# A change to a kernel

A Trainium2 kernel in Tile for eight cores. Each change is traced through the code before it is run; then its result is given, and at the end why.

## The reference

~~~python
import jax, jax.numpy as jnp
from jax import lax
import numpy as np
D_MODEL = 1024
BATCH = 1
SEQ = 512
DEPTH = 2
N_MIXERS = 2
N_A = (DEPTH + 1) // 2
N_B = DEPTH // 2
HG_EXPAND = 128
HG_HEADS = D_MODEL // 128
HG_FDIM = HG_HEADS * HG_EXPAND
HG_VDIM = D_MODEL // HG_HEADS
HG_CHUNK = 64
FOX_HEAD_DIM = 64
FOX_HEADS = D_MODEL // FOX_HEAD_DIM
FOX_BLOCK = 128
D_FF = 4 * D_MODEL
N_MOD = 6
EPS = 1e-6
kernel_name = "hybrid_hgrn2_fox_adaln_block"
def rmsnorm(x, w):
    xf = x.astype(jnp.float32)
    y = xf * lax.rsqrt(jnp.mean(xf * xf, axis=-1, keepdims=True) + EPS)
    return (y * w.astype(jnp.float32)).astype(x.dtype)
def modulate(x, w, shift, scale):
    return rmsnorm(x, w) * (1 + scale[:, None, :]) + shift[:, None, :]
def hgrn2_mixer(h, w_in, w_out, lb, gn_w):
    B, S, _ = h.shape
    H, dk, dv, C = HG_HEADS, HG_EXPAND, HG_VDIM, HG_CHUNK
    N = S // C
    proj = h @ w_in
    q, fz, i, g = jnp.split(proj, [HG_FDIM, 2 * HG_FDIM, 2 * HG_FDIM + D_MODEL], axis=-1)
    q = jax.nn.silu(q.astype(jnp.float32))
    lbf = lb.astype(jnp.float32)
    logf = jnp.logaddexp(jnp.log(lbf), jnp.log1p(-lbf) + jax.nn.log_sigmoid(fz.astype(jnp.float32)))
    k = -jnp.expm1(logf)
    v = i.astype(jnp.float32)
    def to_chunks(t, d):
        return t.reshape(B, N, C, H, d).transpose(1, 0, 3, 2, 4)
    qc, kc, gc, vc = to_chunks(q, dk), to_chunks(k, dk), to_chunks(logf, dk), to_chunks(v, dv)
    causal = jnp.tril(jnp.ones((C, C), dtype=bool))
    def step(state, inp):
        qb, kb, gb, vb = inp
        G = jnp.cumsum(gb, axis=2)
        diff = G[:, :, :, None, :] - G[:, :, None, :, :]
        decay = jnp.exp(jnp.where(causal[:, :, None], diff, -jnp.inf))
        A = jnp.einsum('bhtk,bhsk,bhtsk->bhts', qb, kb, decay)
        o = jnp.einsum('bhts,bhsv->bhtv', A, vb) + jnp.einsum('bhtk,bhkv->bhtv', qb * jnp.exp(G), state)
        G_last = G[:, :, -1:, :]
        new_state = jnp.exp(G_last[:, :, 0, :])[..., None] * state + \
            jnp.einsum('bhsk,bhsv->bhkv', kb * jnp.exp(G_last - G), vb)
        return new_state, o
    state0 = jnp.zeros((B, H, dk, dv), jnp.float32)
    _, o = lax.scan(step, state0, (qc, kc, gc, vc))
    o = o.transpose(1, 0, 3, 2, 4).reshape(B, S, H, dv)
    o = rmsnorm(o, gn_w).reshape(B, S, D_MODEL)
    o = (o * jax.nn.silu(g.astype(jnp.float32))).astype(h.dtype)
    return o @ w_out
def fox_mixer(h, w_in, b_f, qn_w, kn_w, w_out):
    B, S, _ = h.shape
    H, dh, blk = FOX_HEADS, FOX_HEAD_DIM, FOX_BLOCK
    proj = h @ w_in
    q, k, v, g, fz = jnp.split(proj, [D_MODEL, 2 * D_MODEL, 3 * D_MODEL, 4 * D_MODEL], axis=-1)
    q = rmsnorm(q.reshape(B, S, H, dh), qn_w).transpose(0, 2, 1, 3)
    k = rmsnorm(k.reshape(B, S, H, dh), kn_w).transpose(0, 2, 1, 3)
    v = v.reshape(B, S, H, dh).transpose(0, 2, 1, 3)
    logf = jax.nn.log_sigmoid(fz.astype(jnp.float32) + b_f.astype(jnp.float32))
    F = jnp.cumsum(logf, axis=1).transpose(0, 2, 1)
    scale = 1.0 / np.sqrt(dh)
    kpos = jnp.arange(S)
    def block(bi):
        start = bi * blk
        qb = lax.dynamic_slice_in_dim(q, start, blk, axis=2)
        Fq = lax.dynamic_slice_in_dim(F, start, blk, axis=2)
        s = jnp.einsum('bhqd,bhkd->bhqk', qb, k).astype(jnp.float32) * scale
        s = s + (Fq[..., :, None] - F[..., None, :])
        qpos = start + jnp.arange(blk)
        s = jnp.where(kpos[None, :] <= qpos[:, None], s, -jnp.inf)
        p = jax.nn.softmax(s, axis=-1)
        return jnp.einsum('bhqk,bhkd->bhqd', p.astype(v.dtype), v)
    o = lax.map(block, jnp.arange(S // blk))
    o = o.transpose(1, 0, 3, 2, 4).reshape(B, S, D_MODEL)
    o = o * jax.nn.sigmoid(g)
    return o @ w_out
def sqrelu_mlp(h, w1, w2):
    a = jax.nn.relu(h @ w1)
    return (a * a) @ w2
def setup_float32(seed: int = 0) -> dict:
    key = jax.random.key(0)
    ks = jax.random.split(key, 20)
    D, F = D_MODEL, HG_FDIM
    nrm = jax.random.normal
    return {
        "x": nrm(ks[0], (BATCH, SEQ, D), jnp.float32),
        "c": nrm(ks[1], (BATCH, D), jnp.float32),
        "w_mod": nrm(ks[2], (DEPTH, D, N_MOD * D), jnp.float32) * (0.5 * D ** -0.5),
        "b_mod": nrm(ks[3], (DEPTH, N_MOD * D), jnp.float32) * 0.02,
        "norm1_w": 1.0 + 0.05 * nrm(ks[4], (DEPTH, D), jnp.float32),
        "norm2_w": 1.0 + 0.05 * nrm(ks[5], (DEPTH, D), jnp.float32),
        "hg_w_in": nrm(ks[6], (N_A, D, 2 * F + 2 * D), jnp.float32) * D ** -0.5,
        "hg_w_out": nrm(ks[7], (N_A, D, D), jnp.float32) * D ** -0.5,
        "hg_lb": 0.5 * nrm(ks[8], (DEPTH + 1, F), jnp.float32),
        "hg_gn_w": 1.0 + 0.05 * nrm(ks[9], (N_A, HG_VDIM), jnp.float32),
        "fox_w_in": nrm(ks[10], (N_B, D, 4 * D + FOX_HEADS), jnp.float32) * D ** -0.5,
        "fox_b_f": jax.random.uniform(ks[11], (N_B, FOX_HEADS), jnp.float32, 1.0, 4.0),
        "fox_qn_w": 1.0 + 0.05 * nrm(ks[12], (N_B, FOX_HEAD_DIM), jnp.float32),
        "fox_kn_w": 1.0 + 0.05 * nrm(ks[13], (N_B, FOX_HEAD_DIM), jnp.float32),
        "fox_w_out": nrm(ks[14], (N_B, D, D), jnp.float32) * D ** -0.5,
        "mlp_w1": nrm(ks[15], (DEPTH, D, D_FF), jnp.float32) * D ** -0.5,
        "mlp_w2": nrm(ks[16], (DEPTH, D_FF, D), jnp.float32) * D_FF ** -0.5,
        "final_w": 1.0 + 0.05 * nrm(ks[17], (D,), jnp.float32),
    }
def reference_float32(x, c, w_mod, b_mod, norm1_w, norm2_w, hg_w_in, hg_w_out, hg_lb, hg_gn_w,
              fox_w_in, fox_b_f, fox_qn_w, fox_kn_w, fox_w_out, mlp_w1, mlp_w2, final_w):
    lb_all = jnp.cumsum(jax.nn.softmax(hg_lb.astype(jnp.float32), axis=0), axis=0)
    c_act = jax.nn.silu(c)
    for i in range(DEPTH):
        mod = c_act @ w_mod[i] + b_mod[i]
        sh1, sc1, g1, sh2, sc2, g2 = jnp.split(mod, N_MOD, axis=-1)
        h = modulate(x, norm1_w[i], sh1, sc1)
        j = i // N_MIXERS
        if i % N_MIXERS == 0:
            y = hgrn2_mixer(h, hg_w_in[j], hg_w_out[j], lb_all[i], hg_gn_w[j])
        else:
            y = fox_mixer(h, fox_w_in[j], fox_b_f[j], fox_qn_w[j], fox_kn_w[j], fox_w_out[j])
        x = x + g1[:, None, :] * y
        h = modulate(x, norm2_w[i], sh2, sc2)
        x = x + g2[:, None, :] * sqrelu_mlp(h, mlp_w1[i], mlp_w2[i])
    return rmsnorm(x, final_w)
_drawn_inputs = setup_float32
def setup_float32(seed=0):
    import zlib
    import numpy as np
    out = dict(_drawn_inputs(seed))
    spreads = {}
    factors = {'norm1_w': 3.949,
     'hg_lb': 8.0,
     'hg_gn_w': 4.854,
     'fox_qn_w': 21.494,
     'fox_kn_w': 8.0,
     'norm2_w': 4.5}
    for name, (base, spread) in spreads.items():
        noise = np.random.default_rng([zlib.crc32(name.encode()), seed]).standard_normal(out[name].shape)
        drawn = base * np.exp(spread * noise) if base else spread * noise
        out[name] = __import__('jax').numpy.asarray(drawn.astype(out[name].dtype))
    for name, factor in factors.items():
        out[name] = (out[name] * factor).astype(out[name].dtype)
    return out
def setup_inputs():
    return {k: jnp.asarray(v).astype(jnp.bfloat16) for k, v in setup_float32(0).items()}
def reference(**inputs):
    out = reference_float32(**{k: v.astype(jnp.float32) for k, v in inputs.items()})
    return jax.tree.map(lambda v: v.astype(jnp.bfloat16), out)
~~~

## The kernel

This version passes the check below. Parts that the changes do not touch are left out, as marked.

~~~python
import numpy as np
import concourse.bass as bass
from concourse import mybir
AF = mybir.ActivationFunctionType
ALU = mybir.AluOpType
AX = mybir.AxisListType
BF = mybir.dt.bfloat16
F32 = mybir.dt.float32
G = [list(range(8))]
R8 = ("core_a", "core_b", "hbm")
EPS = 1e-6
D, S = 1024, 512
NH = 2
N = S // NH
NB = N // 128
# ... lines 16 to 56 left out
def _body(tc, nc, ins, outs, cp, wk, pp):
    import ml_dtypes
    C = _consts()
    V, SC, PE, PL = nc.vector, nc.scalar, nc.tensor, nc.gpsimd
    ctr = [0]
    def nm(p):
        ctr[0] += 1
        return f"{p}_{ctr[0]}"
    def sb(shape, dt=F32, name="t"):
        return cp.tile(shape, dt, name=nm(name))
    def wt(shape, dt=F32, tag="t", bufs=2):
        return wk.tile(shape, dt, name=nm(tag), tag=tag, bufs=bufs)
# ... lines 69 to 74 left out
    def psa():
# ... lines 76 to 78 left out
    def pso():
        return ps("o", 2)
    def warm(n, alloc=psf):
        p = alloc()
        for _ in range(n):
            PE.matmul(p[:], lhsT=onesb[:, 0:128], rhs=onesb[:], start=True, stop=True)
    early = np.concatenate([C["eye"], C["masks"]], 1).astype(ml_dtypes.bfloat16)
    late = np.concatenate([C["causal"], C["bd"], C["sel"], C["tri"]], 1).astype(ml_dtypes.bfloat16)
# ... lines 87 to 91 left out
    def gate(ap):
# ... lines 93 to 102 left out
    wmod = [sb([128, 6144], BF, "wmod") for _ in range(2)]
# ... lines 104 to 125 left out
    nf = sb([128, S], BF, "nf")
    AT = sb([128, 4, 128], BF, "AT")
    PL.memset(AT[:], 0.0)
    hbrow, mbrow0, mbrow1, fbrow = (sb([128, n], BF, "brow") for n in (512, 512, 512, 514))
    PL.memset(hbrow[:], 0.0)
    splts = [sb([128, NB, 128], BF, "spl") for _ in range(NH)]
    th = sb([128, 1], F32, "cth")
    SC.activation(th[:], c_col[:], AF.Tanh, scale=0.5)
    ch = sb([128, 1], F32, "ch")
    V.tensor_scalar(ch[:], th[:], 0.5, 0.5, op0=ALU.mult, op1=ALU.add)
    cact = sb([128, 1], BF, "cact")
    V.tensor_mul(cact[:], ch[:], c_col[:])
    p = pso()
# ... lines 139 to 149 left out
    def open_exchanges(which, tiles, views=()):
        if "cm" in coll:
            coll["cm"].__exit__(None, None, None)
        if which is None:
            return
        coll["dst"] = {k: t[:] for k, t in tiles.items()}
        n = len(tiles)
        if views:
            for k, f in views.items():
                coll["dst"][k] = f(tiles)
        coll["cm"] = tc.collective(replica_groups=G, shared_outs=[t[:] for t in tiles.values()], sems=len(coll["dst"]), stream="x")
        coll["cc"] = coll["cm"].__enter__()
        coll["sem"] = dict(zip(coll["dst"], coll["cc"].sems))
    def send(key, src, a2a=False):
        cc, dst, sem = coll["cc"], coll["dst"][key], coll["sem"][key]
        if a2a:
            inc = cc.remote_dma_broadcast_einops(dst, src, remote_sem=sem, rearrange="R p S f -> S p R f")
        else:
            inc = cc.remote_dma_broadcast_einops(dst, src, remote_sem=sem, repeat="R p f -> S p R f")
        cc.wait_inc(sem, inc, acquire=[dst])
        return dst
    def big(tag):
        return wt([128, 8, N], BF, tag, 4)
    def small():
        return wt([128, 8, NB], F32, "sse", 12)
    open_exchanges("start", {
        "xT": xT, "xss": sb([128, 8, 4], F32, "xsse"), "mod0a": sb([128, 8, 16], F32, "mevery"),
        "mod0b": sb([128, 8, 32], F32, "mevery"), "o0": big("exA"), "o1": big("exA"), "x0": big("exA"), "x1": big("exA"),
        "t0": small(), "t1": small(), "mod1": sb([128, 8, 48], F32, "mevery")})
    send("xT", xb[:])
# ... lines 180 to 184 left out
    xsse = send("xss", xss[:])
    mod = [sb([128, 48], F32, "mod") for _ in range(2)]
    pmod_tile = [None]
    def mod_mm(l, a, b, p=None):
        o_ = a
        if p is None:
# ... lines 191 to 201 left out
    def mod_recv(l, a, b, every):
        msum = sb([128, b - a], F32, "msum")
        V.tensor_reduce(msum[:], every.rearrange("p r f -> p f r"), axis=AX.X, op=ALU.add)
        V.tensor_add(mod[l][:, a:b], msum[:], bmod[l][:, a:b])
    mev = send("mod0a", mod_out(mod_mm(0, 0, 16)))
# ... lines 207 to 210 left out
    gate(hw[0:1, 0, 128:129])
    load_hw(1)
    gate(hw[0:1, 0, 384:385])
    load_hw(3)
    gate(hw[0:1, 0, 256:257])
# ... lines 216 to 227 left out
    w2 = [sb([128, 4, 1024], BF, "w2") for _ in range(2)]
# ... lines 229 to 233 left out
    fo = sb([128, 8, 128], BF, "fo")
    ld(cst2[:], late_d[:, :])
    ld(bfbc[:], ins["fox_b_f"][0:1, :].to_broadcast([128, 2]))
    ld(fo[:], ins["fox_w_out"][0].rearrange("(k p) c -> p k c", p=128))
# ... lines 238 to 249 left out
    V.tensor_reduce(lbm[:], lcol[:], axis=AX.X, op=ALU.max, negate=True)
    lbe = sb([128, 3], F32, "lbe")
    lbs = sb([128, 1], F32, "lbs")
    SC.activation(lbe[:], lcol[:], AF.Exp, bias=lbm[:], accum_out=lbs[:])
# ... lines 254 to 258 left out
    V.tensor_scalar(oml[:], lb[:], -1.0, 1.0, op0=ALU.mult, op1=ALU.add)
    fb = sb([128, 1], F32, "fb")
    V.tensor_scalar(fb[:], oml[:], 0.5, None, op0=ALU.mult)
# ... lines 262 to 264 left out
    V.tensor_scalar(ka[:], oml[:], 0.25, None, op0=ALU.mult)
    kb = sb([128, 1], F32, "kb")
    V.tensor_scalar(kb[:], oml[:], -0.25, None, op0=ALU.mult)
    warm(7, pso)
    def own(dst, src, k):
        tmp = sb([128, k, 8], F32, "owntmp")
        V.tensor_mul(tmp[:], src.rearrange("p (m k) -> p m k", k=8), oneh[:].unsqueeze(1).to_broadcast([128, k, 8]))
        V.tensor_reduce(dst, tmp[:], axis=AX.X, op=ALU.add)
# ... lines 273 to 281 left out
    def stats_0(sse, nb=NB):
        ss = wt([128, nb], F32, f"ss{nb}")
        V.tensor_reduce(ss[:], sse.rearrange("p r b -> p b r"), axis=AX.X, op=ALU.add)
        var = wt([128, nb], F32, f"var{nb}")
        V.tensor_scalar(var[:], ss[:], 1.0 / D, EPS, op0=ALU.mult, op1=ALU.add)
# ... lines 287 to 296 left out
    def stats_act(sse, nb=NB, split=True):
        ss = wt([128, nb], F32, f"ss{nb}")
        V.tensor_reduce(ss[:], sse.rearrange("p r b -> p b r"), axis=AX.X, op=ALU.add)
        lv = wt([128, nb], F32, f"var{nb}")
        SC.activation(lv[:], ss[:], AF.Ln, bias=epscol[:], scale=1.0 / D)
        r = wt([128, nb], F32, f"rs{nb}")
        SC.activation(r[:], lv[:], AF.Exp, scale=-0.5)
        sd = wt([128, nb], BF, f"sd{nb}")
        SC.activation(sd[:], lv[:], AF.Exp, scale=0.5)
        return r, sd, split_cols(r[:], nb) if split else None
    def stats_b(a, nb=NB, alloc=pss, act=True, rb=True):
        r, sd, hl = a
        p = alloc() if nb == 2 else pso()
        p2 = p[:, 256:512] if nb == 2 else pso()[:]
# ... lines 311 to 314 left out
        std_row = wt([128, nb * 128], BF, f"std_row{nb}", 1 if nb == 4 else 2)
        if act:
            V.tensor_copy(std_row[:], p[:, 0:nb * 128])
# ... lines 318 to 320 left out
        return dict(r=r[:], std_row=std_row, r_bc=r_bc, p=p, p2=p2)
# ... lines 322 to 331 left out
    for k in range(8):
        if k % 4 == 3:
            SC.activation(xT[:, k, :], xT[:, k, :], AF.Copy, scale=A1[:, k:k + 1])
        else:
            V.tensor_scalar(xT[:, k, :], xT[:, k, :], A1[:, k:k + 1], None, op0=ALU.mult)
# ... lines 337 to 339 left out
    def bias_cols(sh, w, chunks, ncol, rows=True, alloc=pss):
        p = alloc()
# ... lines 342 to 345 left out
        if not rows:
            bf = sb([128, 4], F32, "bcolf")
            if alloc is not pss:
# ... lines 349 to 351 left out
        bc = sb([128, 5], BF, "bcol")
        lo, hi = chunks[0], min(chunks[-1] + 1, 4)
        V.tensor_copy(bc[:, lo:hi], p[:, lo:hi])
        if chunks[-1] == 4:
            V.tensor_copy(bc[0:ncol - 512, 4:5], p[0:ncol - 512, 4:5])
        return bc
    def bias_rows(bc, r, chunks, ncol, act=False):
        p = pss()
        for m in chunks:
            if m < 4:
                PE.matmul(p[:, m * 128:(m + 1) * 128], lhsT=bc[:, m:m + 1].to_broadcast([128, 128]), rhs=identb, start=True, stop=True)
# ... lines 363 to 367 left out
        if chunks[-1] == 4:
            mw = ncol - 512
            p = psf()
            PE.matmul(p[0:1, 0:mw], lhsT=bc[0:mw, 4:5], rhs=identb[0:mw, 0:mw], start=True, stop=True)
            SC.activation(r[0:1, 512:ncol], p[0:1, 0:mw], AF.Copy)
    def mm8(p, w, c0, cn, xa):
        for k in range(8):
            PE.matmul(p, lhsT=w[:, k, c0:c0 + cn], rhs=xa[:, k, :], start=(k == 0), stop=False)
    def r1(p, c0, cn, brow, std_row):
        PE.matmul(p, lhsT=brow[:, c0:c0 + cn], rhs=std_row[:], start=False, stop=True)
    def mm8_tok(p, w, c0, cn, xa, b):
        for k in range(8):
            PE.matmul(p, lhsT=xa[:, k, b * 128:(b + 1) * 128], rhs=w[:, k, c0:c0 + cn], start=(k == 0), stop=False)
    def r1_tok(p, c0, cn, brow, std_row, b):
        PE.matmul(p, lhsT=std_row[:, b * 128:(b + 1) * 128], rhs=brow[:, c0:c0 + cn], start=False, stop=True)
    xa = xT
    pf = psb()
    def pfk(*ks):
        for k in ks:
            PE.matmul(pf[:], lhsT=hw[:, k, 0:128], rhs=xa[:, k, :], start=(k == 0), stop=False)
# ... lines 388 to 391 left out
    r_bc, std_row, r = st["r_bc"], st["std_row"], st["r"]
    bias_rows(bc0, hbrow, [0, 1], 512)
    pq = psb()
    def pqk(*ks):
        for k in ks:
            PE.matmul(pq[:], lhsT=hw[:, k, 128:256], rhs=xa[:, k, :], start=(k == 0), stop=False)
    pqk(0, 1, 2, 3)
    r1(pf[:], 0, 128, hbrow, std_row)
    zf = sb([128, S], F32, "zf4")
    for h in range(NH):
        sl = slice(h * N, (h + 1) * N)
        V.tensor_mul(zf[:, sl], pf[:, sl], r_bc[:, sl])
        SC.activation(zf[:, sl], zf[:, sl], AF.Tanh, scale=0.5)
# ... lines 405 to 407 left out
    r1(pq[:], 128, 128, hbrow, std_row)
    T = sb([128, S], F32, "T4")
    V.tensor_scalar(T[:], zf[:], fb[:], fa[:], op0=ALU.mult, op1=ALU.add)
    KLs = [wt([128, S], BF, "KL4", 8)]
    SC.activation(KLs[0][:], zf[:], AF.Identity, bias=ka[:], scale=kb[:])
# ... lines 413 to 436 left out
    SC.activation(tq[:], zq[:], AF.Tanh, scale=0.5)
# ... lines 438 to 441 left out
    for i in range(2):
        pv = psa()
        for b in range(2 * i, 2 * i + 2):
            mm8_tok(pv[:, (b % 2) * 128:(b % 2 + 1) * 128], hw, 384, 128, xa, b)
            r1_tok(pv[:, (b % 2) * 128:(b % 2 + 1) * 128], 384, 128, hbrow, std_row, b)
        pvs.append(pv)
    QR = wt([128, S], BF, "QR4", 3)
    V.scalar_tensor_tensor(QR[:], tq[:], 1.0, zq[:], op0=ALU.add, op1=ALU.mult)
    q2 = wt([128, S], BF, "QR4", 3)
    V.tensor_mul(q2[:], QR[:], T[:])
    pa = [psb() for _ in range(2)]
    pmod = mod_mm(0, 16, 48)
    pcol = pmod_tile[0][:, 64:75]
    PE.matmul(pcol, lhsT=rows2[:], rhs=identb[0:11, 0:11], start=True, stop=True)
# ... lines 456 to 462 left out
    p67 = pso()
    pg = psf()
    def pgk(k):
        PE.matmul(pg[:], lhsT=hw[:, k, 256:384], rhs=xa[:, k, :], start=(k == 0), stop=False)
# ... lines 467 to 485 left out
    PL.tensor_scalar(q3[:], bl(QR, 3), tot[:, 2:3], None, op0=ALU.mult)
    k0 = sb([128, 128], BF, "k0")
    PL.tensor_scalar(k0[:], bl(KL, 0), tot[:, 1:2], None, op0=ALU.mult)
    px = pso()
    for i in range(2):
        PE.matmul(bl(px, i), lhsT=bl(KL, 2 * i), rhs=bl(QR, 2 * i + 1), start=True, stop=True)
# ... lines 492 to 497 left out
    def put_v(b):
        SC.activation(v[:, b, :], pvs[b // 2][:, (b % 2) * 128:(b % 2 + 1) * 128], AF.Copy, scale=r[:, b:b + 1])
# ... lines 500 to 506 left out
    zg = sb([128, S], BF, "zg4")
# ... lines 508 to 512 left out
    def fine_sum(i):
        with nc.allow_low_precision(reason="one level is nonzero per entry"):
            V.tensor_reduce(a32[:, 2 * i:2 * i + 2, :], am[:, 2 * i:2 * i + 2, :, :].rearrange("p b l t -> p b t l"), axis=AX.X, op=ALU.add)
# ... lines 516 to 519 left out
    def gate_z(h):
        V.tensor_mul(half(zg, h), half(pg, h), half(r_bc, h))
        SC.activation(half(tg, h), half(zg, h), AF.Tanh, scale=0.5)
    po = [None] * NH
    o = [None] * NH
    def out_blocks(h):
        po[h] = pso()
        for b in range(2):
# ... lines 528 to 533 left out
            for i, (l_, r_) in enumerate(mm):
# ... lines 535 to 538 left out
    def out_stat(sq):
# ... lines 540 to 543 left out
        V.tensor_scalar(ms[:], pm[:, 0:NB], 1.0 / 128.0, EPS, op0=ALU.mult, op1=ALU.add)
# ... lines 545 to 547 left out
    def out_bc(rso):
        hl = split_cols(rso[:], NB)
        pb = psa()
        bcast_cols(pb, hl, NB)
        return pb
    def out_send(h, pb):
        gg = wt([128, N], F32, "gg")
        V.scalar_tensor_tensor(gg[:], pb[:, 0:N], gnh[:], half(gatet, h), op0=ALU.mult, op1=ALU.mult)
        o2 = wt([128, N], BF, "o2")
        V.tensor_mul(o2[:], po[h][:, 0:N], gg[:])
        o[h] = send(f"o{h}", o2[:])
    def gate_t(h):
        V.scalar_tensor_tensor(half(gatet, h), half(tg, h), 1.0, half(zg, h), op0=ALU.add, op1=ALU.mult)
# ... lines 561 to 565 left out
    ph = psa()
    for i, kk in enumerate((k0[:], bl(KL, 1))):
        for j, qq in enumerate((bl(QR, 2), q3[:])):
# ... lines 569 to 578 left out
    r1(pg[:], 256, 128, hbrow, std_row)
    mev = send("mod0b", mine0)
# ... lines 581 to 590 left out
    V.tensor_scalar(gnh[:], cols2[:, 8:9], 0.5, None, op0=ALU.mult)
# ... lines 592 to 600 left out
    modo = [sb([128, 6], F32, "modo") for _ in range(2)]
    Aown = {}
    def make_A(l, i, w):
        t = sb([128, 1], F32, "Aown")
        V.tensor_scalar(t[:], modo[l][:, 3 * i + 1:3 * i + 2], 1.0, None, op0=ALU.add)
        V.tensor_mul(t[:], t[:], w)
        Aown[l, i] = t
    own(modo[0][:], mod[0][:], 6)
    make_A(0, 1, own_nw[:, 2:3])
    kncol = cols2[:, 10:11]
    fw = wt([128, 8, 514], BF, "xf", 1)
# ... lines 612 to 615 left out
    def load_fw(i):
        sec = (0, 1, 3, 2)[i]
        gate(fw[0:1, 0, i * 128:i * 128 + 1])
        ld(fw[:, :, i * 128:(i + 1) * 128], fwd[:, :, bass.ds(pid_sp * 128 + sec * 1024, 128)])
# ... lines 620 to 623 left out
    xres = {h: xown[:, h * N:(h + 1) * N] for h in range(NH)}
    xe, sse, gr2s, recvs, r2s = {}, {}, {}, {}, {}
    def sumsq(x, h, alloc=pss):
        nb = 1 if h in ("q0", "q1") else NB
        if alloc is not pss:
# ... lines 629 to 632 left out
        p = alloc()
        for b in range(nb):
            PE.matmul(p[:, b:b + 1], lhsT=sq[:, b * 128:(b + 1) * 128], rhs=onesb[:, 0:1], start=True, stop=True)
        ssp = wt([128, nb], F32, f"ssp{nb}")
        V.tensor_copy(ssp[:], p[:, 0:nb])
        sse[h] = send(f"t{h}", ssp[:])
    def send_x(h, A, alloc=pss, act=False):
        x = xres[h]
        xa = wt([128, N], BF, "xa")
        if act:
            SC.activation(xa[:], x, AF.Copy, scale=A)
        else:
            V.tensor_scalar(xa[:], x, A, None, op0=ALU.mult)
        xe[h] = send(f"x{h}", xa[:])
        if act:
            yield
        yield from sumsq(x, h, alloc)
    def send_final(h):
        x = xa = xres[h]
        n = 128 if h in ("q0", "q1") else N
        yield
        p = pso()
        for b in range(n // 128):
            PE.matmul(p[:, b * 128:(b + 1) * 128], lhsT=xa[:, b * 128:(b + 1) * 128], rhs=diagfw, start=True, stop=True)
        xt = wt([128, n], BF, "xt" if n == N else "xtq")
        V.tensor_copy(xt[:], p[:, 0:n])
        xe[h] = send(f"x{h}", xt[:])
# ... lines 660 to 666 stand in the diff
        yield
        xn = wt([128, N], F32, "xn", 2)
        V.scalar_tensor_tensor(xn[:], p[:, 0:N], g, xres[h], op0=ALU.mult, op1=ALU.add)
        xres[h] = xn[:]
        yield from send_x(h, A, act=act)
    def mlpsum(h, A, alloc=pss):
        p = pso()
        n = 128 if h in ("q0", "q1") else N
        for k in range(8):
            PE.matmul(p[:, 0:n], lhsT=identb, rhs=recvs[h][:, k, :], start=(k == 0), stop=(k == 7))
        if alloc is not pss:
            yield
        y = wt([128, n], F32, "tf")
        V.tensor_mul(y[:], p[:, 0:n], gr2s[h])
        if alloc is not pss:
            yield
        xn = wt([128, n], F32, "xn2", 2) if A is not None else wt([128, n], BF, "xa" if n == N else "xaq")
        V.tensor_add(xn[:], y[:], xres[h])
        xres[h] = xn[:]
        if alloc is not pss:
            yield
        yield from (send_final(h) if A is None else send_x(h, A, alloc))
    def x_tokens(h):
        xb = wt([128, N], BF, "varrow")
        PL.tensor_copy(xb[:], xres[h])
        yield
        p = pso()
# ... lines 694 to 698 left out
    def tok_sum(q, h):
        xT, r2, k_ = r2s["x"], r2s[h][:, q:q + 1], f"q{q}"
        pA, pB = pso(), psa()
# ... lines 702 to 705 left out
        V.scalar_tensor_tensor(xs, pB[:, 0:128], r2, xT[:, q, 1, :], op0=ALU.mult, op1=ALU.add)
        sq = wt([128, N], BF, "sq")[:, 0:128]
        ssp = wt([128, 1], F32, "ssp1")
        SC.activation(sq, xs, AF.Square, accum_out=ssp[:])
        sse[k_] = send(f"t{k_}", ssp[:])
        xt = wt([128, 128], BF, "xtq")
        V.scalar_tensor_tensor(xt[:], pA[:, 0:128], r2, xT[:, q, 0, :], op0=ALU.mult, op1=ALU.add)
        xe[k_] = send(f"x{k_}", xt[:])
    bcol0 = [None]
    def mlp(h, l, brow, g, alloc, early, quarters=False, banks=None):
        xa = xe[h]
        a2 = wt([128, 4, N], BF, "a2")
        pl = [alloc() for _ in range(2)] if banks is None else {}
        st, zt = {}, {}
        def z(m):
# ... lines 721 to 723 left out
            V.scalar_tensor_tensor(t, st["std_row"][:], (brow or bcol0[0])[:, m:m + 1], pl[m][:, 0:N], op0=ALU.mult, op1=ALU.add)
            V.scalar_tensor_tensor(a2[:, m, :], t, 0.0, t, op0=ALU.max, op1=ALU.mult)
        def zpair():
            zt[0] = wt([128, 512], BF, "ar")
            for m in range(2):
                V.scalar_tensor_tensor(zt[0][:, m * N:(m + 1) * N], st["std_row"][:], (brow or bcol0[0])[:, m:m + 1], pl[m][:, 0:N], op0=ALU.mult, op1=ALU.add)
            for m in range(2):
                t = zt[0][:, m * N:(m + 1) * N]
                V.scalar_tensor_tensor(a2[:, m, :], t, 0.0, t, op0=ALU.max, op1=ALU.mult)
        def up(m, ks=range(8)):
            if banks is not None:
                if ks[0] == 0:
                    pl[m] = banks[m]()
                for k in ks:
                    PE.matmul(pl[m][:, 0:N], lhsT=w1[l][:, k, m * 128:(m + 1) * 128], rhs=xa[:, k, :], start=(k == 0), stop=(k == 7))
                return
            for k in ks:
                PE.matmul(pl[m // 2][:, (m % 2) * N:(m % 2 + 1) * N], lhsT=w1[l][:, k, m * 128:(m + 1) * 128], rhs=xa[:, k, :], start=(k == 0 and m % 2 == 0), stop=False)
        def act(i):
            for j in range(2):
                m = 2 * i + j
                PE.matmul(pl[i][:, j * N:(j + 1) * N], lhsT=brow[:, m * 128:(m + 1) * 128], rhs=st["std_row"][:], start=False, stop=(j == 1))
# ... lines 746 to 761 left out
        if early is True:
            st.update(stats_b(sta))
        up(1, range(4))
        if early == "mid":
            r2s[h] = wt([128, NB], F32, "r2q", 1)
            PL.tensor_tensor(r2s[h][:], sta[0][:], sta[0][:], op=ALU.mult)
# ... lines 768 to 771 left out
        if banks is not None:
# ... lines 773 to 795 left out
        def make_gr2():
            V.scalar_tensor_tensor(gr2[:], st["r_bc"][:], g, st["r_bc"][:], op0=ALU.mult, op1=ALU.mult)
        part = wt([128, 8, N], BF, "part", 1)
        if quarters:
# ... lines 800 to 808 left out
            pA, pB, pB2, pC = alloc(), psf(), psb(), psb()
# ... lines 810 to 822 left out
            recvs["q0"] = send("aq0", pq_[0], True)
# ... lines 824 to 827 left out
            pD, pE = alloc(), alloc()
# ... lines 829 to 832 left out
            recvs["q1"] = send("aq1", pq_[1], True)
# ... lines 834 to 838 left out
                    PE.matmul(p[:, j * N:(j + 1) * N], lhsT=w2[l][:, k, m * 128:(m + 1) * 128], rhs=a2[:, k, :], start=(k == 0 and j == 0), stop=(k == 3 and j == 1))
        for i in range(4):
            p = alloc() if i != 1 else None
            if i == 0:
                down(p, i, (0, 1))
                p1 = psf()
                down(p1, 1, (0, 1))
                yield "d0"
                down(p, i, (2, 3))
            elif i == 1:
                p = p1
                down(p, i, (2, 3))
            else:
                down(p, i, range(4))
            dst = part[:, 2 * i:2 * i + 2, :]
            if i % 2 == 0:
                V.tensor_copy(dst, p[:])
                if i == 0:
                    make_gr2()
            else:
                SC.activation(dst, p[:], AF.Copy)
            if i < 3:
                yield f"d{i}"
        recvs[h] = send(f"a{h}", part[:], True)
    kT = [sb([128, S], BF, "kT") for _ in range(2)]
# ... lines 864 to 869 stand in the diff
        def v(s, b):
            if b == 0:
                s.pv = psb()
            for k in range(8):
                PE.matmul(s.pv[:, b * 130:b * 130 + 130], lhsT=s.xa[:, k, b * 128:(b + 1) * 128], rhs=fw[:, k, 384:514], start=(b == 0 and k == 0), stop=False)
        def st0(s):
            s.st = stats_0(sse[s.h])
        def k(s, a=0, b=8):
            if a == 0:
                s.pk = [psf() if s.h else psb(), None]
            for k in range(a, b):
                PE.matmul(s.pk[0][:, 0:N], lhsT=fw[:, k, 128:256], rhs=s.xa[:, k, :], start=(k == 0), stop=False)
        def st1(s):
            s.st = stats_1(s.st)
        def st1a(s):
            var, r, nb = s.st
            s.sd = wt([128, nb], BF, f"sd{nb}")
            V.tensor_mul(s.sd[:], var[:], r[:])
        def st1b(s):
            var, r, nb = s.st
            s.hl = wt([128, 2, nb], BF, f"hl{nb}")
            V.tensor_copy(s.hl[:, 0, :], r[:])
        def st1c(s):
            var, r, nb = s.st
            V.tensor_sub(s.hl[:, 1, :], r[:], s.hl[:, 0, :])
            s.st = (r, s.sd, s.hl)
        def st2(s, part=None):
            if part in (None, 0):
                st = stats_b(s.st, alloc=pso if s.h else pss, act=part is None)
                s.r_bc, s.std_row, s.r, s.sp_, s.p2 = st["r_bc"], st["std_row"], st["r"], st["p"], st["p2"]
            if part == 1:
                V.tensor_copy(s.std_row[:], s.sp_[:, 0:N])
            if part == 2:
                SC.activation(s.r_bc[:], s.p2[:, 0:N], AF.Copy)
        def zp(s):
            for b in range(NB):
                PE.matmul(s.pv[:, b * 130:b * 130 + 130], lhsT=s.std_row[:, b * 128:(b + 1) * 128], rhs=s.brow[:, 384:514], start=False, stop=(b == NB - 1))
# ... lines 907 to 912 left out
        def var(s):
            s.varrow = wt([128, N], BF, "varrow")
            V.tensor_mul(s.varrow[:], s.std_row[:], s.std_row[:])
        def zv(s, b):
            if 1:
                V.scalar_tensor_tensor(s.zz[:, b, :], s.pv[:, b * 130 + 128:b * 130 + 130], s.r[:, b:b + 1], bfbc[:], op0=ALU.mult, op1=ALU.add)
        def za(s, i=None):
            if i != 1:
                s.az = wt([128, NB, 2], F32, "az")
                V.scalar_tensor_tensor(s.az[:], s.zz[:], -1.0, s.zz[:], op0=ALU.mult, op1=ALU.max)
            if i != 0:
                V.tensor_scalar(s.zz[:], s.zz[:], 0.0, None, op0=ALU.min)
        def q(s, a=0, b=8):
            if a == 0:
                s.pk[1] = psb() if s.h else psa()
            for k in range(a, b):
                PE.matmul(s.pk[1][:, 0:N], lhsT=fw[:, k, 0:128], rhs=s.xa[:, k, :], start=(k == 0), stop=False)
        def kb(s, i=0):
            PE.matmul(s.pk[i][:, 0:N], lhsT=s.brow[:, 128 - 128 * i:256 - 128 * i], rhs=s.std_row[:], start=False, stop=True)
# ... lines 932 to 935 left out
        def ls(s, i):
            if i == 0:
                SC.activation(s.az[:], s.az[:], AF.Exp, scale=-1.0)
            else:
                SC.activation(s.az[:], s.az[:], AF.Ln, bias=1.0)
        def vf(s):
            for b in range(NB):
                SC.activation(vF[:, s.h * NB + b, :].rearrange("p (h c) -> p h c", h=2)[:, :, 0:64], s.pv[:, b * 130:b * 130 + 128].rearrange("p (h c) -> p h c", h=2), AF.Copy, scale=s.r[:, b:b + 1])
        def F1(s):
            src = wt([128, 4, 2], F32, "fsrc")
            if s.h == 0:
                V.memset(src[:, 2, :], 0.0)
            else:
                V.tensor_add(src[:, 2, :], nl[:, 0, :], nl[:, 1, :])
            V.tensor_sub(src[:, 0:2, :], s.az[:], s.zz[:])
            if s.h == 0:
                V.tensor_copy(src[:, 3, :], src[:, 0, :])
                V.tensor_copy(nl[:, 0:2, :], src[:, 0:2, :])
            else:
                V.tensor_add(src[:, 3, :], src[:, 2, :], src[:, 0, :])
            s.src = src[:].rearrange("p a b -> p (a b)")
        def F2(s):
            s.pF = pss()
            PE.matmul(s.pF[:, 0:4], lhsT=trif[:], rhs=s.src[:, 0:4], start=True, stop=False)
            PE.matmul(s.pF[:, 0:4], lhsT=onecol[:].to_broadcast([128, 128]), rhs=s.src[:, 4:8], start=False, stop=True)
        def g(s, a, b):
# ... lines 962 to 970 stand in the diff
            PE.matmul(s.pk[i][:, N:2 * N], lhsT=epsmat[:], rhs=s.varrow[:], start=False, stop=True)
        def ms(s, i, j=None):
            if i == 0 and j != 1:
                s.mst = wt([128, 512], F32, "ms", 1)
            sl = slice(i * N, (i + 1) * N)
            if j != 1:
                SC.activation(s.mst[:, sl], s.pk[i][:, N:2 * N], AF.Ln)
            if j != 0:
                SC.activation(s.mst[:, sl], s.mst[:, sl], AF.Exp, scale=-0.5)
        def Fc(s):
            s.fc = wt([128, NB, 2], F32, "Fc")
            V.tensor_copy(s.fc[:], s.pF[:, 0:2 * NB].rearrange("p (b h) -> p b h", h=2))
            s.splt = splts[s.h]
            V.tensor_copy(s.splt[:, :, 0:2], s.pF[:, 0:2 * NB].rearrange("p (b h) -> p b h", h=2))
        def sp(s):
            hi, mid, lo = (s.splt[:, :, 2 * i:2 * i + 2] for i in range(3))
            res = wt([128, NB, 2], F32, "fsrc2")
            PL.tensor_sub(res[:], s.fc[:], hi)
            PL.tensor_sub(mid, s.fc[:], hi)
            PL.tensor_sub(lo, res[:], mid)
        def kn(s, i):
            sl = slice(64 * i, 64 * i + 64)
            V.scalar_tensor_tensor(kT[i][sl, s.t0:s.t0 + N], s.pk[0][sl, 0:N], kncol[sl, :], s.mst[sl, 0:N], op0=ALU.mult, op1=ALU.mult)
        def qn(s):
            qns[s.h] = wt([128, N], BF, "qn")
            V.scalar_tensor_tensor(qns[s.h][:], s.pk[1][:, 0:N], qncol[:], s.mst[:, N:2 * N], op0=ALU.mult, op1=ALU.mult)
        def nf(s):
            pF = pss()
            for b in range(NB):
                PE.matmul(pF[:, b * 128:(b + 1) * 128], lhsT=s.splt[:, b, :], rhs=identb, start=True, stop=True)
            SC.activation(nf[:, s.t0:s.t0 + N], pF[:, 0:N], AF.Copy)
        def sg0(s):
# ... lines 1003 to 1009 stand in the diff
            e.tensor_scalar(s.zg[:], s.zg[:], 1e15, 1.0, op0=ALU.min, op1=ALU.add)
        def sg2(s, i):
            if i == 0:
                SC.activation(s.zg[:], s.zg[:], AF.Ln)
            else:
                s.gate = wt([128, N], BF, "gate")
# ... lines 1016 to 1021 stand in the diff
            s.tiles = [[(b, 0), (b, 1)] for b in range(NB)] if h == 0 else [[(b, hd)] for b in range(NB) for hd in range(2)]
            s.S, s.X = {}, {}
            s.po = None
        def dims(s, i):
            b = s.tiles[i][0][0]
            qb = s.h * NB + b
            return len(s.tiles[i]), b, qb, (qb + 1) * 128
        def score(s, i, alloc):
            n, b, qb, L = s.dims(i)
            p = alloc()
            for j, (_, hd) in enumerate(s.tiles[i]):
                pj = p[:, j * L:(j + 1) * L]
                PE.matmul(pj, lhsT=s.qn[:, b * 128:(b + 1) * 128], rhs=kT[hd][:, 0:L], start=True, stop=False)
                PE.matmul(pj, lhsT=selb[:, hd, :], rhs=nf[:, 0:L], start=False, stop=False)
                PE.matmul(p[:, j * L + L - 128:(j + 1) * L], lhsT=identb, rhs=causb, start=False, stop=True)
            s.S[i] = p
        def mx(s, i):
            n, b, qb, L = s.dims(i)
            p = s.S[i]
            nmx = wt([128, 2], F32, "nmx", 4)
            V.tensor_reduce(nmx[:, 0:n], p[:, 0:n * L].rearrange("p (j l) -> p j l", j=n), axis=AX.X, op=ALU.max, negate=True)
            s.S[i] = (p, nmx)
        def ex(s, i):
            n, b, qb, L = s.dims(i)
# ... lines 1046 to 1048 left out
            for j in range(n):
                SC.activation(pr[:, j * L:(j + 1) * L], p[:, j * L:(j + 1) * L], AF.Exp, bias=nmx[:, j:j + 1], accum_out=ls[:, j:j + 1])
            s.S[i] = (pr, ls)
        def rcp(s, i):
            n, b, qb, L = s.dims(i)
# ... lines 1054 to 1057 left out
        def norm(s, i, rcp=True):
            if rcp:
                s.rcp(i)
            n, b, qb, L = s.dims(i)
            pr, rl = s.S[i]
            dgs = []
            for j in range(n):
                dg = wt([128, 128], BF, "dg", 4)
                V.tensor_scalar(dg[:], identb, rl[:, j:j + 1], None, op0=ALU.mult)
                dgs.append(dg)
            s.S[i] = (pr, dgs)
        def probs(s, i):
            n, b, qb, L = s.dims(i)
            pr, dgs = s.S[i]
            pt = psa()
            for j in range(n):
                for kb_ in range(qb + 1):
                    c0 = j * L + kb_ * 128
                    PE.matmul(pt[:, c0:c0 + 128], lhsT=pr[:, c0:c0 + 128], rhs=dgs[j][:], start=True, stop=True)
            s.S[i] = pt
        def pt(s, i, e=None):
            n, b, qb, L = s.dims(i)
            pT = wt([128, S], BF, "pT", 3)
            if e is V:
                V.tensor_copy(pT[:, 0:n * L], s.S[i][:, 0:n * L])
            else:
                SC.activation(pT[:, 0:n * L], s.S[i][:, 0:n * L], AF.Copy)
            s.X[i] = pT
        def outp(s, i):
            n, b, qb, L = s.dims(i)
            if s.po is None:
                s.po = pso()
            for j, (_, hd) in enumerate(s.tiles[i]):
                for kb_ in range(qb + 1):
                    c0 = j * L + kb_ * 128
# ... lines 1093 to 1098 stand in the diff
            o[s.h] = send(f"o{s.h}", og[:])
    def final(h):
        nb = 1 if h in ("q0", "q1") else NB
        ss = wt([128, nb], F32, f"ss2{nb}")
        V.tensor_reduce(ss[:], sse[h].rearrange("p r b -> p b r"), axis=AX.X, op=ALU.add)
        r = wt([128, nb], F32, f"fr{nb}")
        SC.activation(r[:], ss[:], AF.Ln, bias=epscol[:], scale=1.0 / D)
        SC.activation(r[:], r[:], AF.Exp, scale=-0.5)
        yield
        ev = xe[h].rearrange("p r (b f) -> p b r f", b=nb)
        for b in range(nb):
            if b:
                yield
            ot = ots[:, 2 + int(h[1]) if nb == 1 else b]
            if h == "q1":
                V.tensor_scalar(ot[:, 0:7, :], ev[:, b, 0:7, :], r[:, b:b + 1], None, op0=ALU.mult)
                SC.activation(ot[:, 7:8, :], ev[:, b, 7:8, :], AF.Copy, scale=r[:, b:b + 1])
            else:
# ... lines 1117 to 1122 stand in the diff
                return False
        return True
    def run(g):
        while step(g):
            pass
    op = [outproj(h, ho, modo[0][:, 2:3], Aown[0, 1][:], pso, h == 1) for h in range(NH)]
    A4 = [0, 1, 2, 3]
    A5 = [0, 1, 2, 3, 4]
    warm(3, psa)
    step(op[0], 2)
    step(op[1])
    run(op[0])
    step(op[1])
    mev1 = send("mod1", mod_out(pmod1[:, 0:48]))
    make_sh(0, 1)
    step(op[1])
    warm(3)
    m0 = mlp(0, 0, None, modo[0][:, 5:6], psb, False, False, (pso, pso, psf, psb))
    qncol = sb([128, 1], F32, "qncol")
    V.tensor_scalar(qncol[:], cols2[:, 9:10], 0.125, None, op0=ALU.mult)
    trif = sb([128, 128], F32, "trif")
    V.tensor_copy(trif[:], cst2[:, 512:640])
    onecol = sb([128, 1], F32, "onecol")
    V.memset(onecol[:], 1.0)
    own_fw = sb([128, 1], F32, "own_fw")
    own(own_fw[:], cols2[:, 0:8], 1)
    V.tensor_scalar(diagfw, identb, own_fw[:], None, op0=ALU.mult)
# ... lines 1150 to 1154 left out
    gate(fw[0:1, 0, 512:513])
    ld(fw[:, :, 512:514], fwd[:, :, bass.ds(pid_sp * 2 + 4096, 2)])
    load_fw(1)
    load_fw(2)
    load_fw(3)
    gate(w1[1][0:1, 0, 0:1])
    ld(w1[1][:], ins["mlp_w1"][1].rearrange("(k p) c -> p k c", p=128))
    open_exchanges("B", {"a0": big("exB"), "x0": big("exB"), "a1": big("exB"), "x1": big("exB"), "t0": small(), "t1": small()})
    mod_recv(1, 0, 48, mev1)
    step(m0)
    own(modo[1][:], mod[1][:], 6)
    step(m0, 3)
    PL.tensor_copy(dcat[:, 1, :], identb)
    for hd in range(2):
        PL.memset(kT[hd][64 - 64 * hd:128 - 64 * hd, :], 0.0)
    PL.memset(vF[:], 0.0)
    m1 = mlp(1, 0, None, modo[0][:, 5:6], psa, True, False, (psa, psa, psb, pso))
    step(m1, 2)
    step(m0, 3)
    run(m0)
    step(m1)
    make_A(1, 0, own_nw[:, 1:2])
    make_A(1, 1, own_nw[:, 3:4])
    make_sh(1, 0)
    make_sh(1, 1)
    gate(w2[1][0:1, 0, 0:1])
    ld(w2[1][:], ins["mlp_w2"][1].rearrange("(k p) c -> p k c", p=128))
    step(m1)
# ... lines 1183 to 1188 stand in the diff
    step(m1, 2)
    run(s0)
    run(m1)
    SC.preload_act_table_set("natural_log_exp_and_others")
    s1 = mlpsum(1, Aown[1, 0][:], psa)
    f0 = fox_proj(0, fbrow)
    f0.v(0)
    f0.st0()
    f0.v(1)
    f0.k()
    f0.st1()
    f0.st2()
    f0.var()
    f0.g(0, 3)
    step(s1)
    f0.kb(0)
    f0.sq(0)
    f0.zp()
    f0.q(0, 4)
    f0.pm(0)
    f0.q(4, 8)
    f0.kb(1)
    step(s1)
    f0.zv(0)
# ... lines 1213 to 1225 left out
    f0.F2()
    f0.pm(1)
    f0.vf()
    f0.ms(1)
    f0.kn(0)
    f0.Fc()
    f0.sp()
    V.tensor_copy(bcol1[:], pbias[:, 0:4])
    run(s1)
    f0.kn(1)
    f0.g(3, 8)
    f0.qn()
    f0.sg0()
    f1 = fox_proj(1, fbrow)
    f0.nf()
    f1.v(0)
    f0.sge()
    a0 = fox_attn(0)
    a0.score(0, psa)
    f1.k(0, 3)
    f1.st0()
    a0.mx(0)
    a0.ex(0)
    a0.score(1, psa)
# ... lines 1250 to 1256 stand in the diff
    f1.st2(0)
    f1.v(1)
# ... lines 1259 to 1266 stand in the diff
    a0.norm(1)
    f1.var()
# ... lines 1269 to 1279 stand in the diff
    f1.ms(0, 1)
# ... lines 1281 to 1289 stand in the diff
    f1.sq(1)
    f1.F2()
    f1.pm(1)
    f1.ms(1)
    f1.kn(0)
    f1.Fc()
    f1.sp()
# ... lines 1297 to 1321 stand in the diff
    a1.probs(0)
    a1.pt(0)
    a1.mx(2)
    run(op[0])
    a1.ex(2)
    a1.norm(1)
    a1.mx(3)
    a1.ex(3)
    m0 = mlp(0, 1, bcol1, modo[1][:, 5:6], psb, False, False, (psb, psb, psf, psa))
    step(m0)
    a1.probs(1)
    a1.pt(1)
    a1.outp(0)
    a1.norm(2)
    a1.norm(3)
    step(m0)
    a1.probs(2)
    a1.pt(2)
    step(m0)
    a1.outp(1)
    a1.probs(3)
    a1.pt(3, V)
    step(m0)
    a1.outp(2)
    f1.sg2(1)
    a1.gate = f1.gate
# ... lines 1348 to 1355 stand in the diff
    step(op[1], 2)
    step(m0, 3)
    run(op[1])
    run(m0)
    m1 = mlp(1, 1, bcol1, modo[1][:, 5:6], psa, "mid", True, (psa, psa, psb, psb))
    xtok = x_tokens(1)
    step(xtok)
    step(m1, 4)
    run(xtok)
    step(m1)
    s0 = mlpsum(0, None)
    step(s0)
    step(m1, 2)
    step(m1)
    step(s0)
    step(m1)
    run(s0)
    ots = wt([128, 4, 8, 128], BF, "xf", 1)
    f0 = final(0)
    step(m1, 2)
    step(f0)
    step(m1)
    step(f0)
    run(m1)
    run(f0)
# ... lines 1381 to 1387 left out
    open_exchanges(None, None)
~~~

## The check

Each version is built for the chip and then run in the instruction-level simulator with its race detector on. The run must end, and the outputs must be finite and agree with the reference within bounds. A version can fail by a data race, a semaphore race, a deadlock, NaN or inf, wrong values, a read of memory that it has not written, or a refusal by the build. The simulator fills memory that was never written with NaN and refuses most reads of bytes that still belong to an earlier tile. Tile gives a tile its slot at its first write; tiles of one tag take their slots in the order in which the code first writes them, while other ready work may be reordered; a deadlock over slots is found when the kernel is built.

## Change 1, to the kernel above

~~~diff
--- before.py
+++ after.py
@@ -660,7 +660,10 @@
         yield from sumsq(x, h)
     def outproj(h, w, g, A, alloc=pso, split=False, act=False):
         p = alloc()
-        for k in range(8):
+        for q in oq if o[h] is None else ():
+            for k in range(8):
+                PE.matmul(p[:, q * 128:(q + 1) * 128], lhsT=w[:, k, :], rhs=oq[q][:, k, :], start=(q == 0 and k == 0), stop=(q == 1 and k == 7))
+        for k in range(8) if o[h] is not None else ():
             if split and k == 4:
                 yield
             PE.matmul(p[:, 0:N], lhsT=w[:, k, :], rhs=o[h][:, k, :], start=(k == 0), stop=(k == 7))
@@ -864,6 +867,7 @@
     vF = sb([128, S // 128, 384], BF, "vF")
     nl = sb([128, 4, 2], F32, "nl")
     qns = [None] * NH
+    nbg = sb([128, 1], F32, "nbg")
     class fox_proj:
         def __init__(s, h, brow):
             s.h, s.brow, s.xa, s.t0 = h, brow, xe[h], h * N
@@ -962,9 +966,7 @@
             if a == 0:
                 s.pg = pso()
             for k in range(a, b):
-                PE.matmul(s.pg[:, 0:N], lhsT=fw[:, k, 256:384], rhs=s.xa[:, k, :], start=(k == 0), stop=False)
-            if b == 8:
-                r1(s.pg[:, 0:N], 256, 128, s.brow, s.std_row)
+                PE.matmul(s.pg[:, 0:N], lhsT=fw[:, k, 256:384], rhs=s.xa[:, k, :], start=(k == 0), stop=(k == 7))
         def pm(s, i):
             sl = slice(i * N, (i + 1) * N)
             PE.matmul(s.pk[i][:, N:2 * N], lhsT=bdb, rhs=s.sqt[:, sl], start=True, stop=False)
@@ -1003,7 +1005,7 @@
             s.zg = wt([128, N], F32, "zf")
             V.tensor_mul(s.zg[:], s.pg[:, 0:N], s.r_bc[:])
         def sge(s):
-            SC.activation(s.zg[:], s.zg[:], AF.Exp, scale=-1.0)
+            SC.activation(s.zg[:], s.zg[:], AF.Exp, bias=nbg[:], scale=-1.0)
         def sg1(s, e=PL):
             if e is PL:
                 s.sge()
@@ -1016,6 +1018,7 @@
                 SC.activation(s.gate[:], s.zg[:], AF.Exp, scale=-1.0)
         def sg1p(s):
             PL.tensor_scalar(s.zg[:], s.zg[:], 1e15, 1.0, op0=ALU.min, op1=ALU.add)
+    oq = {}
     class fox_attn:
         def __init__(s, h):
             s.h, s.qn, s.first = h, qns[h], True
@@ -1093,6 +1096,18 @@
                     PE.matmul(s.po[:, b * 128:(b + 1) * 128], lhsT=vF[:, kb_, 128 * hd:128 * hd + 128], rhs=s.X[i][:, c0:c0 + 128],
                               start=s.first, stop=(i == len(s.tiles) - 1 and j == n - 1 and kb_ == qb))
                     s.first = False
+        def outq(s, i, alloc):
+            n, b, qb, L = s.dims(i)
+            s.pob = alloc()
+            for j, (_, hd) in enumerate(s.tiles[i]):
+                for kb_ in range(qb + 1):
+                    c0 = j * L + kb_ * 128
+                    PE.matmul(s.pob[:, 0:128], lhsT=vF[:, kb_, 128 * hd:128 * hd + 128], rhs=s.X[i][:, c0:c0 + 128],
+                              start=(j == 0 and kb_ == 0), stop=(j == n - 1 and kb_ == qb))
+        def ogq(s, i):
+            og = wt([128, 128], BF, "o2q")
+            V.tensor_mul(og[:], s.pob[:, 0:128], s.gate[:, i * 128:(i + 1) * 128])
+            oq[i] = send(f"o0q{i}", og[:])
         def og(s):
             og = wt([128, N], BF, "o2")
             V.tensor_mul(og[:], s.po[:, 0:N], s.gate[:])
@@ -1117,6 +1132,8 @@
                 V.tensor_scalar(ot[:], ev[:, b, :, :], r[:, b:b + 1], None, op0=ALU.mult)
             t0 = (N + 128 * int(h[1]) if nb == 1 else h * N) + b * 128
             nc.sync.dma_start(out=outs[0][0, t0:t0 + 128, :], in_=ot.rearrange("p r f -> p (r f)"))
+    def quarter(key, q):
+        return lambda tiles: tiles[key][:].rearrange("p r f -> p (r f)").rearrange("p (q r f) -> p q r f", q=2, r=8)[:, q]
     def step(g, n=1):
         for _ in range(n):
             if next(g, 0) == 0:
@@ -1183,6 +1200,7 @@
     bc = bias_cols(shb[1, 0], fw, A5, 514)
     step(m1)
     bias_rows(bc, fbrow, A5, 514, True)
+    V.tensor_scalar(nbg[:], bc[:, 2:3], -1.0, None, op0=ALU.mult)
     step(m1)
     s0 = mlpsum(0, Aown[1, 0][:])
     step(s0)
@@ -1250,7 +1268,9 @@
     f1.st1a()
     f1.st1b()
     f1.st1c()
-    open_exchanges("C", {"o0": big("exA"), "o1": big("exA"), "x0": big("exA"), "x1": big("exA"), "t0": small(), "t1": small()})
+    open_exchanges("C", {"o0": big("exA"), "o1": big("exA"), "x0": big("exA"), "x1": big("exA"), "t0": small(), "t1": small()},
+                   {f"o0q{q}": quarter("o0", q) for q in range(2)})
+    o[0] = None
     a0.mx(1)
     a0.ex(1)
     f1.k(3, 8)
@@ -1259,8 +1279,10 @@
     a0.norm(0)
     f0.sg1(V)
     a0.probs(0)
+    f0.sg2(0)
     a0.pt(0)
-    f0.sg2(0)
+    f0.sg2(1)
+    a0.gate = f0.gate
     f1.st2(1)
     f1.kb(0)
     f1.sq(0)
@@ -1269,11 +1291,11 @@
     f1.zp()
     f1.zv(0)
     f1.zv(1)
+    a0.outq(0, pso)
+    a0.ogq(0)
     f1.za()
     a0.probs(1)
     a0.pt(1)
-    f0.sg2(1)
-    a0.gate = f0.gate
     f1.pm(0)
     f1.ms(0, 0)
     f1.ls(0)
@@ -1281,9 +1303,8 @@
     f1.ls(1)
     f1.st2(2)
     f1.q(0, 3)
-    a0.outp(0)
-    a0.outp(1)
-    a0.og()
+    a0.outq(1, psa)
+    a0.ogq(1)
     f1.F1()
     f1.q(3, 8)
     f1.kb(1)
@@ -1297,25 +1318,24 @@
     for i in range(2):
         PL.tensor_scalar(gcat[:, i, :], dcat[:, i, :], modo[1][:, 5:6], None, op0=ALU.mult)
     f1.kn(1)
-    f1.g(0, 8)
+    f1.nf()
+    op = [outproj(h, fo, modo[1][:, 2:3], Aown[1, 1][:], pso) for h in range(NH)]
+    step(op[0])
+    f1.g(0, 4)
     f1.qn()
-    f1.sg0()
-    f1.nf()
-    f1.vf()
-    f1.sge()
-    op = [outproj(h, fo, modo[1][:, 2:3], Aown[1, 1][:], pso, act=(h == 0)) for h in range(NH)]
     a1 = fox_attn(1)
     step(op[0])
+    f1.vf()
     a1.score(0, psa)
-    step(op[0])
-    f1.sg1p()
     a1.mx(0)
     a1.ex(0)
     a1.score(1, psa)
     a1.mx(1)
+    f1.g(4, 8)
+    f1.sg0()
     a1.ex(1)
-    step(op[0])
-    f1.sg2(0)
+    f1.sge()
+    f1.sg1p()
     a1.score(2, psf)
     a1.score(3, psb)
     a1.norm(0)
@@ -1348,8 +1368,6 @@
     a1.outp(3)
     a1.og()
     step(m0, 2)
-    def quarter(key, q):
-        return lambda tiles: tiles[key][:].rearrange("p r f -> p (r f)").rearrange("p (q r f) -> p q r f", q=2, r=8)[:, q]
     open_exchanges("D", {"a0": big("exB"), "a1": big("exB"), "x0": big("exB"), "x1": big("exB"), "t0": small(), "t1": small()},
                    {f"{a}q{q}": quarter(f"{a}1", q) for a in "axt" for q in range(2)})
     step(m0)
~~~

### Trace

1. Hunks in order.
 - outproj: when `o[h] is None`, 16 matmuls over `oq[0]` and `oq[1]` into two 128-column halves of `p`.
 - `nbg`: a [128,1] F32 tile.
 - `g`: drops the rank-1 bias matmul; the stop moves to k == 7.
 - `sge`: takes `bias=nbg[:]`.
 - `oq = {}`.
 - `outq`/`ogq`: a `pob` PSUM tile, tag `o2q`, keys `o0q0` and `o0q1`.
 - `quarter` is defined earlier.
 - `nbg` is written after `bias_rows`.
 - Exchange C: two views, 8 semaphores instead of 6; `o[0] = None`.
 - The two `f0.sg2` calls move up; `outq`/`ogq` replace `outp`/`og` for a0.
 - f1/a1/op[0] section reordered; `act` dropped; several calls removed and added.
 - The old `quarter` definition is removed.

2. Does outproj still work for layer 0? `for q in oq if o[h] is None else ()` evaluates `oq` only when `o[h]` is None. In layer 0 `out_send` has set both entries, so `oq`, which is bound later, is never looked up. For layer 1, `o[0] = None` runs at exchange C, and both `ogq` calls fill `oq` before `op` is stepped. `o[1]` is set again by `a1.og()`.

3. Accumulation in the new outproj: q=0,k=0 has start=True and clears the bank's bits. Columns 0:128 then accumulate over k=1..7. q=1,k=0 has start=False and meets columns 128:256 whose bits are clear, so it overwrites; k=1..7 add. The Trainium skill's PSUM page states exactly this: a matmul without the first flag overwrites where the bit is clear. The halves are disjoint columns, so the sums are right.

4. Is the gate bias moved correctly? Before, pg = Wx + b·std, and multiplying by `r_bc` gives r·Wx + b. Now zg = r·Wx, and Exp(-zg + nbg) with `nbg` = -`bc[:, 2:3]`. Chunk 2 of `bc` holds features 256..383, which are the partitions of the gate output (`lhsT=fw[:, k, 256:384]`). `A5` includes chunk 2, so `bc[:, 0:5]` is written there. `nbg` is written before `f0.sge()`. The operand is a [128,1] F32 SBUF bias, legal on ScalarE.

5. Views: o0 is [128,8,256], 2048 elements per partition, split as (2,8,128). `quarter("o0", q)` gives [128,8,128], and `og` is [128,128], so `repeat="R p f -> S p R f"` fits. The two views cover disjoint bytes 0..2047 and 2048..4095 of the partition, each with its own semaphore. The lambdas run inside `open_exchanges` for C, after the moved `quarter` definition; D finds it too.

6. outq for a0: tiles are i=0 (b=0, L=128, n=2) and i=1 (b=1, L=256, n=2). i=0: two matmuls, j=0 starts, j=1 stops, c0 = 0 and 128. i=1: four matmuls, c0 = 0, 128, 256, 384; start at the first, stop at the last. `vF` columns 0:128 carry head 0 in rows 0..63 and columns 128:256 carry head 1 in rows 64..127, with `PL.memset(vF[:], 0.0)` supplying zeros. `X[0]` is written by `a0.pt(0)` before `outq(0)`, and `X[1]` by `a0.pt(1)` before `outq(1)`. `a0.gate` is set after `f0.sg2(1)`, ahead of both `ogq` calls.

7. PSUM slots. Tag `o` has 2: f1's stats tile (from `f1.st2(0)`, last read at `f1.st2(2)`), pob0, op[0].p, f1.pg, then a1's po. pob0 takes the second slot while the stats tile lives. op[0].p waits for `ogq(0)`, and f1.pg waits for `f1.st2(2)`; neither depends on a later tile of the tag. a1's po waits for op[0]'s second step, which reads p. `psa` has its slot count in left-out lines; taking 2, as `pvs` needs, pob1 waits for `a0.pt(0)`, a1.score(0) for `a0.pt(1)`, a1.score(1) for `ogq(1)`. No cycle shows up.

8. op[0] stepping: without `act`, step one does the matmuls and yields. Step two forms xn and runs `send_x` and `sumsq` with pss, then probably finishes (lines 629 to 632 are left out). The remaining `run(op[0])` finishes whatever remains, since `next(g, 0)` returns 0 on an exhausted generator. `xe[0]` exists before `mlp(0, 1, ...)` reads it.

9. The f1 gate chain, removed and added calls. The old order was `f1.sg0()`, `f1.sge()`, `f1.sg1p()`, `f1.sg2(0)`, and later `f1.sg2(1)`. The hunk removes `f1.sg0()`, `f1.sge()`, `f1.sg1p()` and `f1.sg2(0)`, and adds back `f1.sg0()`, `f1.sge()`, `f1.sg1p()`. Is `f1.sg2(0)` called elsewhere? The hunk header says 25 old and 24 new lines, and both counts match the printed lines, so nothing is hidden inside it. From `a1.probs(0)` to `a1.outp(2)` every line is printed, and the next gate call is `f1.sg2(1)`. Could another method take over the Ln? `sg1p` does only `1e15, 1.0, op0=ALU.min, op1=ALU.add`; `sge` does only Exp. The Ln lies solely in the `if i == 0` arm of `sg2`. It is lost for f1.

10. Consequence. With u = 1 + e^(-z), the intended gate is exp(-ln u) = 1/u, the sigmoid. Now `SC.activation(s.gate[:], s.zg[:], AF.Exp, scale=-1.0)` reads u itself and gives exp(-u). z=0: u=2, 0.135 instead of 0.5. z large: u=1, 0.368 instead of 1. z=-2: u=8.39, 0.00023 instead of 0.107. Everything is finite, all bytes are written, and a1 multiplies tokens 256..511 by it in `a1.og()`.

11. Does that show in the output? The fox branch has norm1_w scaled by 3.949, so v and the gate input have a spread near 4, and more than 60% of the gated output disappears on half the tokens. Set against the residual after layer 0's squared-relu MLP (norm2_w scaled by 4.5), this is roughly a tenth of x, which the second squared-relu MLP carries on. An error of many percent over half the rows is well above bf16 rounding. The bounds themselves are not printed, so a loose one remains a small possibility.

12. Remaining places: f1.nf stays ahead of `a1.score(0)`; `f1.vf()` precedes `a1.outp(0)`; `f1.g(4, 8)` precedes `f1.sg0()`, and k==7 stops the group. `o2q` adds 512 bytes over two slots.

13. Weighing: the quarter sends, PSUM groups and slot orders traced hold on the printed lines. The dropped Ln for f1 is certain on every schedule and produces finite, wrong gates for the second half of the sequence. The forecast is a run that ends, free of races, with values off the reference.

Verdict before the run: it gives wrong values (chance of passing: 4 in 100).

### Result

The version gave wrong values.

~~~text
AssertionError: relative error 4.758104e-02 > 2e-2
assert 0.04758103807943271 < 0.02
~~~

## Trying a fix

Steps 9 and 10 found it: `f1.sg2(0)` was dropped, so the second half's gate is exp(-u). The message's 4.758104e-02 is the measured relative error and 2e-2 its bound. A repair must apply Ln after `f1.sg1p()` and before `f1.sg2(1)`.

~~~diff
--- before.py
+++ after.py
@@ -1337,4 +1337,5 @@
     f1.sge()
     f1.sg1p()
+    f1.sg2(0)
     a1.score(2, psf)
     a1.score(3, psb)
~~~

The restored call turns u into ln u in place, so `f1.sg2(1)` again yields 1/u, as it does for f0. It allocates no tile and sends nothing, so slots, PSUM and semaphores stay as in the run that ended. Its input is ready after `f1.sg1p()`, and the gate is formed much later. The remaining risk is a smaller numeric error hidden by this one, for example in the moved gate bias or the quarter layout; both check out on the printed lines. Chance of passing: 94 in 100.

The patched version passed the check.

The pass confirms that the missing Ln was the fault and that no second one pushes the output past the bound; the patched version was not run on a chip. The patch cures the fault. It puts back one dropped stage and keeps the quarter sends, the moved bias and the new outproj. The printed lines show no other instance to mend: f0 has both `sg2` calls.

## Why change 1 failed

The deciding rule is the code's own formula: Ln followed by Exp with `scale=-1.0` is a reciprocal only when both stages run on the same `s.zg`. Before the change, `f1.sg2(0)` stood after `f1.sg1p()` and supplied the first stage. `s.zg` is rewritten in place, so nothing is left unwritten when a stage is missing. A chip computing the same instructions would get the same wrong gate.

The trace in hindsight. The forecast was right. Step 9 decided it, by listing the removed calls against those added back. Step 10's wrong gates recount, but it is false in "instead of 0.107": 1/8.39 is 0.119, which leaves its argument unchanged. Step 4 is false in "so `bc[:, 0:5]` is written there": column 4 is written only on partitions 0 and 1, by `bc[0:ncol - 512, 4:5]`; column 2, the one that `nbg` reads, is written in full. The patched version keeps `outq`, the two views, `nbg` and the new outproj, so its pass bears out the conclusions of steps 3 to 6 in the simulator. Steps 7 and 8 rested on left-out lines: the slot count of `psa` was taken as 2, and the yields in `sumsq` were guessed. Step 11's "roughly a tenth of x" was an estimate; the message gives only the final relative error.

To carry over. When a change reorders a split computation called in stages, list every removed stage call and find each one, or what replaces it, again per instance; a missing in-place stage can leave finite, fully written data that only the comparison with the reference catches.
